# A change to a kernel

A Trainium2 kernel in Tile. Each change is traced through the code before it is run; then its result is given, and at the end why.

## The inputs

From the reference program:

~~~python
D_MODEL = 2048
BATCH = 1
SEQ = 512
DEPTH = 2
DEC_BATCH = 8
DEC_SEQ = 8
PAST_LEN = 2048
PAGE_SIZE = 128
HEAD_DIM = 128
MEM_HEADS = 4
MEM_WIDTH = MEM_HEADS * HEAD_DIM
N_MEM = 256
MIX_WIDTH = D_MODEL - MEM_WIDTH
N_A_LAYERS = DEPTH // 2
N_B_LAYERS = DEPTH - N_A_LAYERS
CONV_CH = MIX_WIDTH
CONV_WIDTH = 31
B_GROUPS = ((128, 1), (512, 4), (2048, 16))
N_GROUPS = len(B_GROUPS)
B_HEADS_PER_GROUP = MIX_WIDTH // (N_GROUPS * HEAD_DIM)
B_HEADS = N_GROUPS * B_HEADS_PER_GROUP
B_OUT = B_HEADS_PER_GROUP * HEAD_DIM
REL_BUCKETS = 32
REL_MAX_DIST = max(w for w, _ in B_GROUPS)
Q_BLOCK = 128
LN_EPS = 1e-5
ALPHA = (2 * DEPTH) ** 0.25
BETA = (8 * DEPTH) ** -0.25
NEG_INF = -1e30
A_IN_WIDTH = 3 * CONV_CH + 2 * MEM_WIDTH
B_IN_WIDTH = B_HEADS * HEAD_DIM + B_OUT + 2 * MEM_WIDTH
kernel_name = 'yoco_conformer_dilated_attn_decoder_step'
_drawn_inputs = setup_inputs
def setup_inputs(seed: int = 0) -> dict:
    key = jax.random.key(seed)
    ks = iter(jax.random.split(key, 32))
    f32 = jnp.float32
    def nrm(shape, scale):
        return jax.random.normal(next(ks), shape, f32) * scale
    kv_scale = jnp.array([1.0, BETA], f32)
    inp = {}
    inp['x_prompt'] = nrm((BATCH, SEQ, D_MODEL), 1.0)
    inp['x_sample'] = nrm((DEC_BATCH, DEC_SEQ, D_MODEL), 1.0)
    inp['state_conv'] = nrm((N_A_LAYERS, DEC_BATCH, CONV_WIDTH - 1, CONV_CH), 0.5)
    for g, (w, _) in enumerate(B_GROUPS):
        inp['state_kv_g%d' % g] = nrm((DEC_BATCH, min(w, PAST_LEN), 2, B_HEADS_PER_GROUP, HEAD_DIM), 1.0) * kv_scale[None, None, :, None, None]
    inp['cache_mem_kv'] = nrm((DEPTH, DEC_BATCH, N_MEM, 2, MEM_HEADS, HEAD_DIM), 1.0) * kv_scale[None, None, None, :, None, None]
    inp['mem_prompt'] = nrm((BATCH, N_MEM, D_MODEL), 1.0)
    inp['a_w_in'] = nrm((N_A_LAYERS, D_MODEL, A_IN_WIDTH), D_MODEL ** -0.5)
    inp['a_w_dw'] = nrm((N_A_LAYERS, CONV_WIDTH, CONV_CH), CONV_WIDTH ** -0.5)
    inp['a_b_dw'] = nrm((N_A_LAYERS, CONV_CH), 0.01)
    inp['a_cn_g'] = 1.0 + nrm((N_A_LAYERS, CONV_CH), 0.01)
    inp['a_cn_b'] = nrm((N_A_LAYERS, CONV_CH), 0.01)
    inp['a_w_out'] = nrm((N_A_LAYERS, CONV_CH + MEM_WIDTH, D_MODEL), (CONV_CH + MEM_WIDTH) ** -0.5 * BETA)
    inp['b_w_in'] = nrm((N_B_LAYERS, D_MODEL, B_IN_WIDTH), D_MODEL ** -0.5)
    inp['b_w_out'] = nrm((N_B_LAYERS, B_OUT + MEM_WIDTH, D_MODEL), (B_OUT + MEM_WIDTH) ** -0.5 * BETA)
    inp['w_kv_shared'] = (nrm((D_MODEL, 2, B_HEADS * HEAD_DIM), D_MODEL ** -0.5) * kv_scale[None, :, None]).reshape(D_MODEL, 2 * B_HEADS * HEAD_DIM)
    inp['w_mem_kv'] = (nrm((DEPTH, D_MODEL, 2, MEM_WIDTH), D_MODEL ** -0.5) * kv_scale[None, None, :, None]).reshape(DEPTH, D_MODEL, 2 * MEM_WIDTH)
    inp['rel_bias'] = nrm((REL_BUCKETS, B_HEADS), 0.5)
    inp['ln_g'] = 1.0 + nrm((DEPTH, D_MODEL), 0.01)
    inp['ln_b'] = nrm((DEPTH, D_MODEL), 0.01)
    return inp
def setup_inputs(seed=0):
    import zlib
    import numpy as np
    out = dict(_drawn_inputs(seed))
    spreads = {}
    factors = {'cache_mem_kv': 5.265,
     'a_b_dw': 8.0,
     'a_cn_g': 8.0,
     'a_cn_b': 8.0,
     'b_w_in': 4.0,
     'b_w_out': 3.917,
     'rel_bias': 8.0,
     'ln_g': 3.924,
     'ln_b': 3.993}
    for name, (base, spread) in spreads.items():
        noise = np.random.default_rng([zlib.crc32(name.encode()), seed]).standard_normal(out[name].shape)
        drawn = base * np.exp(spread * noise) if base else spread * noise
        out[name] = jnp.asarray(drawn.astype(out[name].dtype))
    for name, factor in factors.items():
        out[name] = (out[name] * factor).astype(out[name].dtype)
    return out
~~~

## The kernel

This version passes the check below. Parts that the changes do not touch are left out, as marked.

~~~python
import math
from collections import deque
from contextlib import ExitStack
import numpy as np
import concourse.bass as bass
import concourse.tile as tile
from concourse import mybir
from concourse._compat import with_exitstack
F32 = mybir.dt.float32
F32R = mybir.dt.float32r
AF = mybir.ActivationFunctionType
OP = mybir.AluOpType
AX = mybir.AxisListType
D = 2048
KT = 16
TP, TS = 512, 64
T = TP + TS
NMEM = 256
HD = 128
CH = 1536
NCT = CH // 128
TAPS = 31
HIST = TAPS - 1
# ... lines 24 to 38 left out
def _onehots():
    def vec(js, d):
        js = np.asarray(js)
        row = np.where((js >= 0) & (js <= 128), _bucket(d * np.clip(js, 0, 128)), 32)
# ... lines 43 to 56 left out
@with_exitstack
def trunk(ctx, tc, xt, memt, wm, wa, wao, wb, wbo, cst, scv, kc, rest, mc, relb, oneh,
          o_y, o_cp, o_cs, o_kv, o_kvn, o_kc, o_rest, o_mem):
# ... lines 60 to 66 stand in the diff
    names = [0]
    def u(shape, dt=F32, name="u"):
        names[0] += 1
        return U.tile(list(shape), dt, tag="u", name=f"{name}{names[0]}")
# ... lines 71 to 73 left out
    def at(shape=(128, 512)):
        names[0] += 1
        return psum.tile(list(shape), F32, tag="at", bufs=4, name=f"at{names[0]}")
    def cast(ap):
        return ap.bitcast(F32)
    consts = cpool.tile([128, 128 + 12 * 31 + 3 * 12 + 4 * 16], F32, name="consts")
    nc.scalar.dma_start(consts, cst)
    ident = consts[:, 0:128]
    dw = consts[:, 128:500]
    b_dw, cn_g, cn_b = (consts[:, 500 + 12 * i:512 + 12 * i] for i in range(3))
    lng = [consts[:, 536 + 16 * i:552 + 16 * i] for i in range(2)]
    lnb = [consts[:, 568 + 16 * i:584 + 16 * i] for i in range(2)]
# ... lines 86 to 90 left out
    pe = [cpool.tile([128, 512], F32, name=f"pe{i}") for i in range(2)]
    for t_ in qe + pe:
        nc.gpsimd.memset(t_, 0.0)
# ... lines 94 to 149 stand in the diff
                for _ in ln.popleft():
                    pass
    def run_steps(upto=None):
# ... lines 153 to 190 stand in the diff
        return ps[:, :, 0:n]
    def two(t_, n=288):
        return t_.rearrange("p (c n) -> p c n", c=2)
    chunk_list = []
# ... lines 195 to 201 stand in the diff
    def open_extra():
        scopes["kv"].close()
        scopes["x"] = ExitStack()
        kvp[0] = scopes["x"].enter_context(tc.tile_pool(name="xpool", bufs=7))
    def close_extra():
        scopes["x"].close()
        open_kv()
        cstate["limit"] = len(chunk_list)
# ... lines 210 to 216 stand in the diff
            ctiles[i] = t_
# ... lines 218 to 243 stand in the diff
    def split_f32r(src, shape, name, other=False):
        hi = (extra if other else u)(shape, F32R, name + "h")
        lo = (extra if other else u)(shape, F32R, name + "l")
        nc.scalar.copy(hi, src)
        nc.vector.tensor_tensor(lo, src, cast(hi), op=OP.subtract)
        return hi, lo
    def load_mem():
        his, los = [], []
        raw = []
        def ld(j):
            r = u([128, 2, NMEM], name="memraw")
            nc.sync.dma_start(r, memt[:, 2 * j:2 * j + 2, :])
            raw.append(r)
        def sp(j):
            h, l = split_f32r(raw[j], [128, 2, NMEM], "mem")
            for a in range(2):
                his.append(h[:, a, :])
                los.append(l[:, a, :])
        return ld, sp, his, los
    def mem_kv_units(l, his, los, kt, vt):
        def evac(e):
            def f(ps):
                h = e % 4
                if e < 4:
                    if h % 2 == 0:
                        kt[h] = u([128, 2, NMEM], name="mk")
                        kt[h + 1] = kt[h][:, 1, :]
                        kt[h] = kt[h][:, 0, :]
                    t_ = kt[h]
                else:
                    t_ = u([128, NMEM], name="mkv")
                nc.scalar.copy(t_, ps[:, 0, :NMEM])
                nc.gpsimd.dma_start(o_mem[l, e], t_)
                if e >= 4:
                    if h % 2 == 0:
                        vt[h] = u([128, 2, 2, HD], name="mv")
                        vt[h + 1] = vt[h][:, 1]
                        vt[h] = vt[h][:, 0]
                    def tr():
                        p = at()
                        for a in range(2):
                            nc.tensor.transpose(p[:, a * 128:(a + 1) * 128], t_[:, a * 128:(a + 1) * 128], ident)
                        nc.scalar.copy(vt[h], p[:, 0:256].rearrange("p (a d) -> p a d", a=2))
                        yield
                    lanes[0].append(tr())
            return f
        for e in range(8):
            add_unit(Unit(wm[l, e], KT, his, los, [(0, NMEM)], evac(e)))
    def colsum(s):
        ps = []
        for c in range(2):
            p = at()
            nc.tensor.matmul(p[:, :288], ones, s[:, c * 288:(c + 1) * 288], start=True, stop=True)
            ps.append(p)
        return ps
    def mem_prompt(q, kt, vt, h, sink):
        for half in range(2):
            lg = at()
            for a in range(2):
                t0 = (half * 2 + a) * 128
                nc.tensor.matmul(lg[:, a * 256:(a + 1) * 256], q[:, t0:t0 + 128], kt, start=True, stop=True)
# ... lines 305 to 307 left out
            for a in range(2):
                nc.scalar.activation(P[:, a * 256:(a + 1) * 256], lg[:, a * 256:(a + 1) * 256], AF.Exp,
                                     bias=nm[:, a:a + 1], accum_out=sm[:, a:a + 1])
            nc.vector.reciprocal(rs, sm)
# ... lines 312 to 318 stand in the diff
                    nc.tensor.transpose(pt[:, kk * 256 + a * 128:kk * 256 + a * 128 + 128],
# ... lines 320 to 332 stand in the diff
        yield
        p = at()
        nc.tensor.transpose(p[:, 0:128], ob, ident)
        for h2 in range(2):
            sink(pair * 2 + h2, TP, TS, p[:, h2 * 64:(h2 + 1) * 64])
        yield
    def mem_sample(qs, pair, sink):
        Q = qe[pair]
        for h2 in range(2):
            nc.vector.tensor_copy(diag(Q, h2 * 2, 2), qs[h2].rearrange("p (a b s) -> p a b s", a=2, b=4))
        lg = at()
# ... lines 344 to 357 left out
        acc = None
# ... lines 359 to 363 left out
        acc = at()
        for kk in range(2):
            cv = chunk_next().rearrange("p (r d) -> p r d", d=HD)
            for b in range(4):
                for g in range(4):
                    nc.tensor.matmul(acc[32 * g:32 * g + 32, 0:128],
                                     pe[kk][:, g * 128 + b * 32:g * 128 + b * 32 + 32], cv[:, g * 4 + b, :],
                                     start=(kk == 0 and b == 0), stop=(kk == 1 and b == 3),
                                     tile_position=(0, 32 * g))
# ... lines 373 to 377 left out
        return bass.AP(tensor=t_.tensor, offset=t_.offset + off, ap=ap)
# ... lines 379 to 391 left out
        for p_ in range(2):
# ... lines 393 to 436 left out
    xh, xl = [None] * KT, [None] * KT
# ... lines 438 to 442 left out
        xh[k], xl[k] = split_f32r(xraw.pop(k), [128, T], "x")
    kmem, vmem = [None] * 4, [None] * 4
    mem_kv_units(0, memh, meml, kmem, vmem)
    n_memkv = len(steps)
    for k in range(KT):
        hooks.setdefault(2 * k, []).append(lambda k=k: ld_x(k))
        hooks.setdefault(2 * k + 2 if k < 15 else 31, []).append(lambda k=k: sp_x(k))
    convs = [None] * NCT
    cvs1 = u([128, T], name="cvs1")
    cps = cpool.tile([128, NCT, HIST], F32, name="cps")
    sg = {}
    def ev_gb(j):
        def f(ps):
            sg[j] = u([128, T], name="sg")
            nc.scalar.activation(sg[j][:, 0:TP].rearrange("p (c n) -> p c n", c=2), cols(ps, 256), AF.Sigmoid)
            nc.scalar.activation(sg[j][:, TP:T], ps[:, 1, 256:320], AF.Sigmoid)
        return f
    def ev_ga(j):
# ... lines 461 to 468 stand in the diff
            nc.vector.tensor_tensor(es[:, :, HIST:], ps[:, 1, 256:320].rearrange("p (b s) -> p b s", b=8),
                                    g[:, TP:].rearrange("p (b s) -> p b s", b=8), op=OP.mult)
            nc.gpsimd.dma_start(o_cs[j], es)
            nc.scalar.copy(cps[:, j, :], ep[:, TP:TP + HIST])
            cv = convs[j] = u([128, T], name="conv")
            cs = cv[:, TP:].rearrange("p (b s) -> p b s", b=8)
            def first():
                nc.vector.tensor_scalar(cv[:, 0:TP], ep[:, 0:TP], dw[:, j * 31:j * 31 + 1], b_dw[:, j:j + 1],
                                        op0=OP.mult, op1=OP.add)
                nc.vector.tensor_scalar(cs, es[:, :, 0:8], dw[:, j * 31:j * 31 + 1], b_dw[:, j:j + 1],
                                        op0=OP.mult, op1=OP.add)
# ... lines 480 to 486 left out
            def acc():
# ... lines 488 to 494 left out
    cath, catl = {}, {}
    def ev_qm(h):
        def f(ps):
            t_ = qm[h] = u([128, T], name="qm")
            nc.scalar.activation(two(t_), cols(ps), AF.Copy, scale=SCALE)
        return f
    def ev_gate(dst, h, after=None):
        def f(ps):
            t_ = dst[h] = u([128, T], name="gt")
            nc.scalar.activation(two(t_), cols(ps), AF.Silu)
            if after:
                after(h)
        return f
    def m_sink(gates, outs, base):
        def f(h, t0, n, src):
            if outs[h] is None:
                outs[h] = u([128, T], name="mo")
            nc.vector.tensor_tensor(outs[h][:, t0:t0 + n], src, gates[h][:, t0:t0 + n], op=OP.mult)
        return f
    def mem_tasks(q, kt, vt, gates, outs, base):
        sink = m_sink(gates, outs, base)
        def t1():
            for h in range(4):
                yield from mem_prompt(q[h], kt[h], vt[h], h, sink)
        def t2():
            for p_ in range(2):
                yield from mem_sample([q[p_ * 2 + i][:, TP:T] for i in range(2)], p_, sink)
        lanes[0].append(t1())
        lanes[1].append(t2())
    def cat_split(outs, base):
# ... lines 525 to 531 stand in the diff
        seq += [("gb", j), ("ga", j)]
        if j == 2:
            seq += [("qm", i) for i in range(4)]
        if j == 3:
            seq += [("gm", i) for i in range(4)]
        if j == 3:
            seq.append(None)
    for it in seq:
        if it is None:
            n_mem = len(steps)
            continue
        kind, j = it
        row, ev, ch = {"gb": (GB, ev_gb, CPS), "ga": (GA, ev_ga, CPS), "qm": (QM, ev_qm, C576),
# ... lines 545 to 552 stand in the diff
        ps = colsum(cvs1)
        cst_["mean"] = u([128, T], name="mean")
        for c in range(2):
            nc.vector.tensor_scalar(cst_["mean"][:, c * 288:(c + 1) * 288], ps[c][:, :288], 1.0 / CH, None, op0=OP.mult)
    def conv_center(j):
        nc.vector.tensor_tensor(convs[j], convs[j], cst_["mean"], op=OP.subtract)
        sq = u([128, T], name="sq")
# ... lines 560 to 562 left out
        else:
            nc.vector.tensor_tensor(cst_["s2"], cst_["s2"], sq, op=OP.add)
    def rstd_of(ps, n):
        st = u([128, T], name="std")
# ... lines 567 to 574 left out
        nc.vector.tensor_tensor(z, z, cst_["rstd"], op=OP.mult)
        nc.scalar.activation(z, z, AF.Silu, bias=cn_b[:, j:j + 1], scale=cn_g[:, j:j + 1])
        nc.vector.tensor_tensor(z, z, gt[j], op=OP.mult)
        cath[j], catl[j] = split_f32r(z, [128, T], "cat", j in (6, 7, 8))
# ... lines 579 to 583 left out
    n_gate = len(steps)
    rr = [None] * KT
    ln = {}
    def ev_out(e, xhs, xls, key):
        st = ln.setdefault(key, {})
        def f(ps):
            r = rr[e] = u([128, T], name="r")
            nc.vector.scalar_tensor_tensor(two(r), two(cast(xhs[e])), ALPHA, cols(ps), op0=OP.mult, op1=OP.add)
            nc.vector.scalar_tensor_tensor(r, cast(xls[e]), ALPHA, r, op0=OP.mult, op1=OP.add)
            if e == 0:
                ps_ = colsum(r)
                st["shift"] = u([128, T], name="shift")
                for c in range(2):
                    nc.vector.tensor_scalar(st["shift"][:, c * 288:(c + 1) * 288], ps_[c][:, :288], 1.0 / 128, None,
                                            op0=OP.mult)
            nc.vector.tensor_tensor(r, r, st["shift"], op=OP.subtract)
            sq = u([128, T], name="sq")
            nc.scalar.activation(sq, r, AF.Square)
            if e == 0:
                st["s1"] = u([128, T], name="s1")
                nc.vector.tensor_copy(st["s1"], r)
                st["s2"] = sq
            else:
                nc.vector.tensor_tensor(st["s1"], st["s1"], r, op=OP.add)
                nc.vector.tensor_tensor(st["s2"], st["s2"], sq, op=OP.add)
        return f
    def ln_stats(key):
        st = ln[key]
        p1 = colsum(st["s1"])
        p2 = colsum(st["s2"])
        m = st["mean"] = u([128, T], name="mean")
        v = u([128, T], name="var")
        for c in range(2):
            s = slice(c * 288, (c + 1) * 288)
            nc.vector.tensor_scalar(m[:, s], p1[c][:, :288], 1.0 / D, None, op0=OP.mult)
            nc.scalar.activation(v[:, s], m[:, s], AF.Square)
            nc.vector.scalar_tensor_tensor(v[:, s], p2[c][:, :288], 1.0 / D, v[:, s], op0=OP.mult, op1=OP.subtract)
# ... lines 621 to 632 stand in the diff
        def __init__(self, d, order):
# ... lines 634 to 644 stand in the diff
        hooks.setdefault(n_out - 17 + 2 * j, []).append(lambda j=j: sp_mem1(j))
    kmem1, vmem1 = [None] * 4, [None] * 4
# ... lines 647 to 656 stand in the diff
    oo = [None] * 4
    def cls_view(t_):
        return t_.rearrange("p (r c i) -> p r c i", r=4, c=2)
    def ps_cls(ps):
        return cols(ps, 256).rearrange("p c (i r) -> p r c i", r=4)
    def ev_q(g, h):
        pr, h2 = divmod(h, 2)
        def f(ps):
            if pr not in qn:
                qn[pr] = u([128, 3, 2, TS], name="qn")
            t_ = q_[g, h] = u([128, TP], name="q")
            for r in range(4):
                nc.scalar.activation(cls_view(t_)[:, r], ps_cls(ps)[:, r], AF.Copy, scale=SCALE)
            nc.vector.tensor_scalar(qn[pr][:, g, h2, :], ps[:, 1, 256:320], SCALE, None, op0=OP.mult)
        return f
    def ev_kv(kind, g, h):
        pr, h2 = divmod(h, 2)
# ... lines 674 to 698 left out
        bias = {}
# ... lines 700 to 705 left out
        acc = None
# ... lines 707 to 763 left out
    def sample_keys(pr):
        L = [u([128, n], name="L") for n in (320, 512, 512, 512)]
        sres[pr] = L
        for i, (c0, n) in enumerate(((0, 320), (320, 512), (832, 512), (1344, 512))):
            nc.sync.dma_start(L[i], tl_[pr, :, c0:c0 + n])
        for g in range(3):
            nc.vector.tensor_copy(diag(qe[g]), qn[pr][:, g].rearrange("p h (a b s) -> p (h a) b s", a=2, b=4))
        mx = small(4, "mx")
        sres[pr, "mx"] = mx
        yield
        for i in (1, 2, 3):
            g = 1 if i == 1 else 2
            lg = at()
            for b in range(4):
                ck = chunk_next().rearrange("p (g n) -> p g n", g=4)
                for rg in range(4):
                    nc.tensor.matmul(lg[32 * rg:32 * rg + 32, :], qe[g][:, rg * 128 + b * 32:rg * 128 + b * 32 + 32],
                                     ck[:, rg, :], start=(b == 0), stop=(b == 3), tile_position=(0, 32 * rg))
                if b < 3:
                    yield
            nc.vector.tensor_tensor_reduce(L[i], lg, L[i], scale=1.0, scalar=LOWEST, op0=OP.add, op1=OP.max,
                                           accum_out=mx[:, i:i + 1])
            yield
    def sample_rest(pr):
# ... lines 788 to 790 left out
        for b in range(4):
            for rg in range(4):
                nc.tensor.matmul(lg[32 * rg:32 * rg + 32, 0:128], qe[0][:, rg * 128 + b * 32:rg * 128 + b * 32 + 32],
                                 ck[:, rg * 4 + b, :], start=(b == 0), stop=False, tile_position=(0, 32 * rg),
                                 skip_group_check=True)
        for g in range(3):
            for rg in range(4):
                h2, bh = divmod(rg, 2)
                nc.tensor.matmul(lg[32 * rg:32 * rg + 32, 128 + 64 * g:192 + 64 * g],
                                 qn[pr][:, g, h2, bh * 32:bh * 32 + 32], kn[pr][:, h2, g, :],
                                 start=False, stop=(g == 2), tile_position=(0, 32 * rg), skip_group_check=True)
        nc.vector.tensor_tensor_reduce(L[0], lg[:, 0:320], L[0], scale=1.0, scalar=LOWEST, op0=OP.add, op1=OP.max,
                                       accum_out=mx[:, 0:1])
        nm, sm, rs = small(1), small(4), small(1)
        nc.vector.reduce_max(nm, mx[:, 0:4], axis=AX.X, negate=True)
        for i in range(4):
# ... lines 807 to 849 stand in the diff
            cv = chunk_next().rearrange("p (r d) -> p r d", d=HD)
            for b in range(4):
# ... lines 852 to 862 stand in the diff
                yield
    def chain(f, *tasks):
        def g(ps):
            f(ps)
# ... lines 867 to 950 stand in the diff
        bg.append((1.3, lambda j=j: conv_center(j)))
    bg.append((0.9, conv_rstd))
# ... lines 953 to 963 stand in the diff
        xh[k] = xl[k] = None
# ... lines 965 to 996 stand in the diff
    import concourse.bacc as _bacc
    from concourse.bass_utils import run_bass_kernel_spmd as _run
# ... lines 999 to 1005 left out
    xt = np.ascontiguousarray(x.reshape(T, KT, 128).transpose(2, 1, 0))
    memt = np.ascontiguousarray(a["mem_prompt"].reshape(NMEM, KT, 128).transpose(2, 1, 0))
    wm = np.stack([slabs(a["w_mem_kv"][l]) for l in range(2)])
    wa = slabs(a["a_w_in"][0])
    wao = a["a_w_out"][0]
    wao = slabs(np.concatenate([wao[CH:], wao[:CH]], 0))
    wb = np.concatenate([slabs(a["b_w_in"][0]), slabs(a["w_kv_shared"])], 0)
    wbo = a["b_w_out"][0]
    wbo = slabs(np.concatenate([wbo[512:], wbo[:512]], 0))
# ... lines 1015 to 1020 left out
    scv = np.zeros((NCT, 128, 8, HIST + 8), f4)
# ... lines 1022 to 1029 left out
    kc = np.empty((2, 26, 128, 2048), f4)
# ... lines 1031 to 1037 left out
    rest = np.ascontiguousarray(a["state_kv_g2"].reshape(8, 128, 16, 1024)[:, :, 8:]).reshape(32, 128, 2048)
    mc = np.empty((2, 2, 4, 128, 2048), f4)
    for l in range(2):
        m = split_heads(a["cache_mem_kv"][l])
        mk = m[:, 0].reshape(2, 2, 2, 2, 2, NMEM, HD)
        mc[l, :, 0:2] = mk.transpose(0, 3, 6, 1, 2, 4, 5).reshape(2, 2, 128, 2048)
        mv = m[:, 1].reshape(2, 2, 2, 4, 2, 128, HD)
# ... lines 1045 to 1061 left out
    cs = r["o_cs"][..., 8:].transpose(2, 3, 0, 1).reshape(1, 8, HIST, CH)
# ... lines 1063 to 1094 left out
~~~

## The check

Each version is built for the chip and then run in the instruction-level simulator with its race detector on. The run must end, and the outputs must be finite and agree with the reference within bounds. A version can fail by a data race, a semaphore race, a deadlock, NaN or inf, wrong values, a read of memory that it has not written, or a refusal by the build. The simulator fills memory that was never written with NaN and refuses most reads of bytes that still belong to an earlier tile. Tile gives a tile its slot at its first write; tiles of one tag take their slots in the order in which the code first writes them, while other ready work may be reordered; a deadlock over slots is found when the kernel is built.

## Change 1, to the kernel above

~~~diff
--- before.py
+++ after.py
@@ -60,7 +60,7 @@
     nc = tc.nc
     ctx.enter_context(tc.manual_schedule())
     cpool = ctx.enter_context(tc.tile_pool(name="cpool", bufs=1))
-    U = ctx.enter_context(tc.tile_pool(name="upool", bufs=65))
+    U = ctx.enter_context(tc.tile_pool(name="upool", bufs=67))
     wpool = ctx.enter_context(tc.tile_pool(name="wpool", bufs=1))
     spool = ctx.enter_context(tc.tile_pool(name="spool", bufs=24))
     psum = ctx.enter_context(tc.tile_pool(name="psum", bufs=1, space=bass.MemoryType.PSUM))
@@ -94,56 +94,75 @@
     def diag(t_, lo=0, n=4):
         return bass.AP(tensor=t_.tensor, offset=t_.offset + lo * 128,
                        ap=[list(t_.ap[0]), [128, n], [40, 4], [1, 8]])
+    scopes = {}
     class Unit:
-        def __init__(self, slab, nk, hi, lo, chunks, evac, need=None):
+        def __init__(self, slab, nk, hi, lo, chunks, evac, ready=None, keep=False, cost=0.3):
             self.slab, self.nk, self.hi, self.lo = slab, nk, hi, lo
-            self.chunks, self.evac, self.need = chunks, evac, need
-    steps = []
+            self.chunks, self.evac, self.ready, self.keep, self.cost = chunks, evac, ready, keep, cost
+    steps, quarters, halves = [], [], []
     raws, splits = {}, {}
-    state = dict(dma=0, split=0, pos=0)
+    state = dict(dma=0, split=0, pos=0, avail=0.0, extra=0.0)
     lanes = [deque(), deque(), deque()]
     bg = deque()
-    bgq = [1.6]
     hooks = {}
-    halves = []
-    def add_unit(un):
-        un.first = len(steps)
+    def add_quarters(un):
+        un.q0 = len(quarters)
         for q in range(un.nk // 4):
             if q % 2 == 0:
                 halves.append((un, q // 2))
-            steps.append((un, q, len(halves) - 1))
+            quarters.append((un, q, len(halves) - 1))
+    def add_unit(un):
+        add_quarters(un)
+        n = un.nk // 4
+        for q in range(n):
+            steps.append((un, q, range(len(un.chunks)), q == n - 1))
+    def add_two(ua, ub):
+        for un in (ua, ub):
+            un.keep = True
+            add_quarters(un)
+        n = ua.nk // 4
+        for c in range(2):
+            for un in (ua, ub):
+                for q in range(n):
+                    steps.append((un, q, [c], q == n - 1 and c == 1))
     def issue_dma(upto):
         while state["dma"] < min(upto, len(halves)):
             i = state["dma"]
             un, h = halves[i]
-            r = wpool.tile([128, 1024], F32, tag="raw", bufs=2, name=f"raw{i}")
+            if "s" in scopes and i % 3:
+                r = scopes["s"][1].tile([128, 1024], F32, tag="raws", bufs=4, name=f"raw{i}")
+            else:
+                r = wpool.tile([128, 1024], F32, tag="raw", bufs=2, name=f"raw{i}")
             nc.sync.dma_start(r, un.slab[:, h * 1024:(h + 1) * 1024])
             raws[i] = r
             state["dma"] += 1
     def issue_split(upto):
-        while state["split"] < min(upto, len(steps)):
+        while state["split"] < min(upto, len(quarters)):
             i = state["split"]
-            un, q, hidx = steps[i]
+            un, q, hidx = quarters[i]
             issue_dma(hidx + 1)
             r = raws[hidx][:, (q % 2) * 512:(q % 2) * 512 + 512]
-            hi = wpool.tile([128, 512], F32R, tag="wh", bufs=4, name=f"wh{i}")
-            lo = wpool.tile([128, 512], F32R, tag="wl", bufs=4, name=f"wl{i}")
+            if un.keep:
+                hi, lo = u([128, 512], F32R, "keep"), u([128, 512], F32R, "keep")
+            else:
+                hi = wpool.tile([128, 512], F32R, tag="wh", bufs=4, name=f"wh{i}")
+                lo = wpool.tile([128, 512], F32R, tag="wl", bufs=4, name=f"wl{i}")
             nc.scalar.copy(hi, r)
             nc.vector.tensor_tensor(lo, r, cast(hi), op=OP.subtract)
             splits[i] = (hi, lo)
             state["split"] += 1
+            state["avail"] -= 0.6
     def stage_lanes():
         for ln in lanes:
             if ln:
                 try:
-                    next(ln[0])
+                    state["avail"] -= next(ln[0]) or 0.0
                 except StopIteration:
                     ln.popleft()
-    def run_bg(quota):
-        while bg and quota > 0:
-            c, f = bg.popleft()
-            f()
-            quota -= c
+    def one_bg():
+        c, f = bg.popleft()
+        f()
+        state["avail"] -= c
     def drain(lane=None):
         for ln in (lanes if lane is None else [lanes[lane]]):
             while ln:
@@ -153,38 +172,42 @@
         upto = len(steps) if upto is None else upto
         while state["pos"] < upto:
             i = state["pos"]
-            un, q, hidx = steps[i]
-            if q == 0:
-                if un.need:
-                    un.need()
+            un, q, cs, last = steps[i]
+            if not hasattr(un, "ps"):
                 names[0] += 1
                 un.ps = psum.tile([128, 2, 512], F32, tag="pp", bufs=2, name=f"pp{names[0]}")
-            issue_split(i + 1)
-            issue_dma(hidx + 2)
-            hi, lo = splits.pop(i)
+            qi = un.q0 + q
+            issue_split(qi + 1)
+            issue_dma(quarters[qi][2] + (6 if "s" in scopes else 2))
+            hi, lo = splits[qi]
             for kk in range(4):
                 k = q * 4 + kk
+                if un.ready:
+                    for c in cs:
+                        un.ready(k, c)
                 w = (hi[:, kk * 128:(kk + 1) * 128], lo[:, kk * 128:(kk + 1) * 128])
                 for a, (wi, xs) in enumerate(((0, un.hi), (0, un.lo), (1, un.hi))):
-                    for c, (c0, n) in enumerate(un.chunks):
+                    for c in cs:
+                        c0, n = un.chunks[c]
                         nc.tensor.matmul(un.ps[:, c, :n], w[wi], xs[k][:, c0:c0 + n],
                                          start=(k == 0 and a == 0), stop=(k == un.nk - 1 and a == 2))
+            state["avail"] += sum(un.chunks[c][1] for c in cs) * 12 / 2400 + state["extra"]
             for f in hooks.pop(i, []):
                 f()
-            issue_split(i + 3)
-            if i and steps[i - 1][0] is not un:
-                prev = steps[i - 1][0]
-                if prev.evac:
-                    prev.evac(prev.ps)
-                    prev.evac = None
+            issue_split(max(v.q0 + w_ for v, w_, _, _ in steps[i:i + 3]) + 1)
+            if i and steps[i - 1][3]:
+                finish_evac()
             stage_lanes()
-            run_bg(bgq[0])
+            state["avail"] = min(state["avail"], 4.0)
+            while bg and state["avail"] > 0:
+                one_bg()
             state["pos"] += 1
     def finish_evac():
         un = steps[state["pos"] - 1][0]
         if un.evac:
             un.evac(un.ps)
             un.evac = None
+            state["avail"] -= un.cost
     C576 = [(0, 288), (288, 288)]
     CPS = [(0, 256), (256, 320)]
     def cols(ps, n=288):
@@ -195,7 +218,6 @@
     cstate = dict(load=0, use=0, limit=8)
     ctiles = {}
     kvp = [None]
-    scopes = {}
     def open_kv():
         scopes["kv"] = ExitStack()
         kvp[0] = scopes["kv"].enter_context(tc.tile_pool(name="kvpool", bufs=2))
@@ -210,7 +232,7 @@
     def chunk_next():
         while cstate["load"] < min(cstate["use"] + 2, cstate["limit"]):
             i = cstate["load"]
-            src, dst = chunk_list[i]
+            src = chunk_list[i]
             names[0] += 1
             t_ = kvp[0].tile([128, 2048], F32, tag="kv", bufs=2, name=f"kv{i}")
             nc.gpsimd.dma_start(t_, src)
@@ -218,26 +240,19 @@
             cstate["load"] += 1
         i = cstate["use"]
         t_ = ctiles.pop(i)
-        if chunk_list[i][1] is not None:
-            nc.gpsimd.dma_start(chunk_list[i][1], t_)
         cstate["use"] += 1
         return t_
-    for p_ in range(2):
-        for c in range(4):
-            chunk_list.append((mc[0, p_, c], None))
+    for l_ in range(2):
+        for p_ in range(2):
+            for c in range(4):
+                chunk_list.append(mc[l_, p_, c])
     for p_ in range(2):
         for c in list(range(1, 13)) + [0] + list(range(13, 26)):
-            chunk_list.append((kc[p_, c], o_kc[p_, c]))
-    for p_ in range(2):
-        for c in range(4):
-            chunk_list.append((mc[1, p_, c], None))
-    rest_pos = [0]
-    def copy_rest(n):
-        for _ in range(n):
-            if rest_pos[0] < 32:
-                i = rest_pos[0]
-                nc.gpsimd.dma_start(o_rest[i], rest[i])
-                rest_pos[0] += 1
+            chunk_list.append(kc[p_, c])
+    copies = [(o_rest[i], rest[i]) for i in range(32)] + [(o_kc[p_, c], kc[p_, c]) for p_ in range(2) for c in range(26)]
+    def copy_some():
+        if copies:
+            nc.gpsimd.dma_start(*copies.pop(0))
     def extra(shape, dt, name):
         names[0] += 1
         return kvp[0].tile(list(shape), dt, tag="x", name=f"{name}{names[0]}")
@@ -312,7 +327,7 @@
             for a in range(2):
                 nc.vector.tensor_scalar(P[:, a * 256:(a + 1) * 256], P[:, a * 256:(a + 1) * 256],
                                         rs[:, a:a + 1], None, op0=OP.mult)
-            yield
+            yield 1.2
             pt = at()
             for a in range(2):
                 for kk in range(2):
@@ -320,13 +335,13 @@
                                         P[:, a * 256 + kk * 128:a * 256 + kk * 128 + 128], ident)
             PT = u([128, 512], name="mpt")
             nc.scalar.copy(PT, pt)
-            yield
+            yield 0.0
             o = at()
             for kk in range(2):
                 nc.tensor.matmul(o[:, 0:256], vt[:, kk, :], PT[:, kk * 256:(kk + 1) * 256],
                                  start=(kk == 0), stop=(kk == 1))
             sink(h, half * 256, 256, o[:, 0:256])
-            yield
+            yield 0.35
     def rows_out(acc, rs, sink, pair):
         ob = u([128, 128], name="ob")
         nc.vector.tensor_scalar(ob, acc[:, 0:128], rs, None, op0=OP.mult)
@@ -461,8 +476,8 @@
         def f(ps):
             ep = u([128, HIST + TP], name="ep")
             es = u([128, 8, HIST + 8], name="es")
-            nc.gpsimd.memset(ep[:, 0:HIST], 0.0)
-            nc.gpsimd.dma_start(es, scv[j])
+            nc.vector.memset(ep[:, 0:HIST], 0.0)
+            nc.sync.dma_start(es, scv[j])
             g = sg.pop(j)
             nc.vector.tensor_tensor(ep[:, HIST:].rearrange("p (c n) -> p c n", c=2), cols(ps, 256),
                                     g[:, 0:TP].rearrange("p (c n) -> p c n", c=2), op=OP.mult)
@@ -525,7 +540,7 @@
         for h in range(len(outs)):
             cath[base + h], catl[base + h] = split_f32r(outs[h], [128, T], "cat")
             outs[h] = None
-    hooks.setdefault(3, []).append(lambda: lanes[2].append(bias_task()))
+    hooks.setdefault(n_memkv + 2, []).append(lambda: lanes[2].append(bias_task()))
     GA, GB, GT, QM, GM = 0, 12, 24, 36, 40
     seq = []
     for j in range(NCT):
@@ -545,8 +560,6 @@
                        "gm": (GM, lambda h: ev_gate(gm, h), C576)}[kind]
         add_unit(Unit(wa[row + j], KT, xh, xl, ch, ev(j)))
     n_seq = len(steps)
-    for i in range(n_memkv, n_seq, 5):
-        hooks.setdefault(i, []).append(lambda: copy_rest(1))
     gt = [None] * NCT
     cst_ = {}
     def conv_mean():
@@ -621,12 +634,12 @@
             nc.scalar.activation(v[:, s], v[:, s], AF.Sqrt, bias=eps, scale=1.0)
         nc.vector.reciprocal(v, v)
         st["rstd"] = v
-    def ln_apply(key, e, l):
+    def ln_apply(key, e, l, s):
         st = ln[key]
         r = rr[e]
-        nc.vector.tensor_tensor(r, r, st["mean"], op=OP.subtract)
-        nc.vector.tensor_tensor(r, r, st["rstd"], op=OP.mult)
-        nc.scalar.activation(r, r, AF.Identity, bias=lnb[l][:, e:e + 1], scale=lng[l][:, e:e + 1])
+        nc.vector.tensor_tensor(r[:, s], r[:, s], st["mean"][:, s], op=OP.subtract)
+        nc.vector.tensor_tensor(r[:, s], r[:, s], st["rstd"][:, s], op=OP.mult)
+        nc.scalar.activation(r[:, s], r[:, s], AF.Identity, bias=lnb[l][:, e:e + 1], scale=lng[l][:, e:e + 1])
         return r
     klist = [12, 13, 14, 15] + list(range(12))
     class Late:
@@ -634,11 +647,12 @@
             self.d, self.order = d, order
         def __getitem__(self, k):
             return self.d[self.order[k]]
+    def cat_ready(k, c):
+        while klist[k] not in cath:
+            one_bg()
     for e in range(KT):
-        add_unit(Unit(wao[e], KT, Late(cath, klist), Late(catl, klist), C576, ev_out(e, xh, xl, "a")))
+        add_unit(Unit(wao[e], KT, Late(cath, klist), Late(catl, klist), C576, ev_out(e, xh, xl, "a"), cat_ready, cost=3.3))
     n_out = len(steps)
-    for i in range(n_seq, n_out, 6):
-        hooks.setdefault(i, []).append(lambda: copy_rest(1))
     ld_mem1, sp_mem1, memh1, meml1 = load_mem()
     for j in range(8):
         hooks.setdefault(n_out - 20 + 2 * j, []).append(lambda j=j: ld_mem1(j))
@@ -647,10 +661,20 @@
     mem_kv_units(1, memh1, meml1, kmem1, vmem1)
     n_fill = len(steps)
     yh, yl = [None] * KT, [None] * KT
-    def ln_a(e):
-        r = ln_apply("a", e, 0)
-        yh[e], yl[e] = split_f32r(r, [128, T], "y")
-        rr[e] = None
+    ydone = set()
+    def ln_a(e, c):
+        s = slice(c * 288, (c + 1) * 288)
+        r = ln_apply("a", e, 0, s)
+        if c == 0:
+            yh[e], yl[e] = u([128, T], F32R, "yh"), u([128, T], F32R, "yl")
+        nc.scalar.copy(yh[e][:, s], r[:, s])
+        nc.vector.tensor_tensor(yl[e][:, s], r[:, s], cast(yh[e])[:, s], op=OP.subtract)
+        ydone.add((e, c))
+        if c == 1:
+            rr[e] = None
+    def y_ready(k, c):
+        while not (ydone >= ({(k, 0), (k, 1)} if c is None else {(k, c)})):
+            one_bg()
     B_Q, B_GT, B_QM, B_GM, B_K, B_V = 0, 12, 16, 20, 24, 36
     q_, k_, v_ = {}, {}, {}
     qn, kn, vn = {}, {}, {}
@@ -807,43 +831,22 @@
             nc.scalar.activation(L[i], L[i], AF.Exp, bias=nm, accum_out=sm[:, i:i + 1])
         nc.vector.reduce_sum(rs, sm[:, 0:4], axis=AX.X)
         nc.vector.reciprocal(rs, rs)
-        yield
-        pv = at()
+        yield 1.0
         pw = at()
-        nvt = u([128, 512], name="nvt")
         nwt = u([128, 256], name="nwt")
-        for h2 in range(2):
-            src = vn[pr][:, h2].rearrange("p g n -> p (g n)")
-            nc.tensor.transpose(pv[:, h2 * 128:(h2 + 1) * 128], src[:, 0:128], ident)
-            nc.tensor.transpose(pv[0:64, 256 + h2 * 128:256 + (h2 + 1) * 128], src[:, 128:192], ident)
         nc.tensor.transpose(pw[:, 0:128], L[0][:, 128:256], ident)
         nc.tensor.transpose(pw[0:64, 128:256], L[0][:, 256:320], ident)
-        nc.vector.tensor_copy(nvt[:, 0:256], pv[:, 0:256])
-        nc.vector.tensor_copy(nvt[0:64, 256:512], pv[0:64, 256:512])
         nc.vector.tensor_copy(nwt[:, 0:128], pw[:, 0:128])
         nc.vector.tensor_copy(nwt[0:64, 128:256], pw[0:64, 128:256])
         nc.gpsimd.dma_start(o_kvn[0, pr], kn[pr].rearrange("p h g n -> p (h g n)"))
-        nc.gpsimd.dma_start(o_kvn[1, pr], vn[pr].rearrange("p h g n -> p (h g n)"))
-        yield
         acc = at()
-        for rg in range(4):
-            h2 = rg // 2
-            o = acc[32 * rg:32 * rg + 32, 0:128]
-            nc.tensor.matmul(o, nwt[:, rg * 32:rg * 32 + 32], nvt[:, h2 * 128:(h2 + 1) * 128],
-                             start=True, stop=False, tile_position=(0, 32 * rg), skip_group_check=True)
-        for rg in range(4):
-            h2 = rg // 2
-            o = acc[32 * rg:32 * rg + 32, 0:128]
-            nc.tensor.matmul(o, nwt[0:64, 128 + rg * 32:128 + rg * 32 + 32],
-                             nvt[0:64, 256 + h2 * 128:256 + (h2 + 1) * 128],
-                             start=False, stop=False, tile_position=(0, 32 * rg), skip_group_check=True)
         blocks = [L[0][:, 0:128]] + [L[i][:, c * 128:(c + 1) * 128] for i in (1, 2, 3) for c in range(4)]
         def weights(i):
             pt = at()
             nc.tensor.transpose(pt[:, 0:128], blocks[i], ident)
             nc.vector.tensor_copy(diag(pe[i % 2]), pt[:, 0:128].rearrange("p (g b s) -> p g b s", g=4, b=4))
         weights(0)
-        yield
+        yield 0.8
         for i in range(13):
             if i < 12:
                 weights(i + 1)
@@ -852,11 +855,34 @@
                 for rg in range(4):
                     nc.tensor.matmul(acc[32 * rg:32 * rg + 32, 0:128],
                                      pe[i % 2][:, rg * 128 + b * 32:rg * 128 + b * 32 + 32], cv[:, rg * 4 + b, :],
-                                     start=False, stop=(i == 12 and b == 3), tile_position=(0, 32 * rg),
+                                     start=(i == 0 and b == 0), stop=False, tile_position=(0, 32 * rg),
                                      skip_group_check=True)
-            yield
+            yield 0.25
+        while not vdone[pr]:
+            yield 0.0
+        pv = at()
+        nvt = u([128, 512], name="nvt")
+        for h2 in range(2):
+            src = vn[pr][:, h2].rearrange("p g n -> p (g n)")
+            nc.tensor.transpose(pv[:, h2 * 128:(h2 + 1) * 128], src[:, 0:128], ident)
+            nc.tensor.transpose(pv[0:64, 256 + h2 * 128:256 + (h2 + 1) * 128], src[:, 128:192], ident)
+        nc.vector.tensor_copy(nvt[:, 0:256], pv[:, 0:256])
+        nc.vector.tensor_copy(nvt[0:64, 256:512], pv[0:64, 256:512])
+        nc.gpsimd.dma_start(o_kvn[1, pr], vn[pr].rearrange("p h g n -> p (h g n)"))
+        yield 0.7
+        for rg in range(4):
+            h2 = rg // 2
+            nc.tensor.matmul(acc[32 * rg:32 * rg + 32, 0:128], nwt[:, rg * 32:rg * 32 + 32],
+                             nvt[:, h2 * 128:(h2 + 1) * 128],
+                             start=False, stop=False, tile_position=(0, 32 * rg), skip_group_check=True)
+        for rg in range(4):
+            h2 = rg // 2
+            nc.tensor.matmul(acc[32 * rg:32 * rg + 32, 0:128], nwt[0:64, 128 + rg * 32:128 + rg * 32 + 32],
+                             nvt[0:64, 256 + h2 * 128:256 + (h2 + 1) * 128],
+                             start=False, stop=True, tile_position=(0, 32 * rg), skip_group_check=True)
         yield from rows_out(acc, rs, o_sink, pr)
         del sres[pr], qn[pr], kn[pr], vn[pr]
+    vdone = [False, False]
     def every(n, gen):
         for _ in gen:
             for _ in range(n):
@@ -867,84 +893,75 @@
             for lane, t_ in tasks:
                 lanes[lane].append(t_)
         return g
-    def add_b(row, ev, ch=CPS):
-        add_unit(Unit(wb[row], KT, yh, yl, ch, ev))
-    spill = tc.dram_tile([4, 128, 512], F32, name="spill")
-    def spill_mem():
-        for i in range(2):
-            nc.gpsimd.dma_start(spill[i], bass.AP(tensor=kmem1[2 * i].tensor, offset=kmem1[2 * i].offset,
-                                                  ap=[list(kmem1[2 * i].ap[0]), [1, 512]]))
-            nc.gpsimd.dma_start(spill[2 + i], bass.AP(tensor=vmem1[2 * i].tensor, offset=vmem1[2 * i].offset,
-                                                      ap=[list(vmem1[2 * i].ap[0]), [1, 512]]))
-    def fetch_mem():
-        for i in range(2):
-            t_ = u([128, 2, NMEM], name="mk")
-            nc.sync.dma_start(t_.rearrange("p a n -> p (a n)"), spill[i])
-            v = u([128, 2, 2, HD], name="mv")
-            nc.sync.dma_start(v.rearrange("p a b d -> p (a b d)"), spill[2 + i])
-            for a in range(2):
-                kmem1[2 * i + a] = t_[:, a, :]
-                vmem1[2 * i + a] = v[:, a]
+    def mark(pr):
+        vdone[pr] = True
+        yield 0.0
     qmb, gmb, mob, gtb = [None] * 4, [None] * 4, [None] * 4, [None] * 4
-    for pr in range(2):
-        for h in (2 * pr, 2 * pr + 1):
-            for g in range(3):
-                ev = ev_q(g, h)
-                if h % 2 and g == 2:
-                    ev = chain(ev, (1, every(3, sample_keys(pr))))
-                add_b(B_Q + g * 4 + h, ev)
-        for h in (2 * pr, 2 * pr + 1):
-            for kind, row in ((0, B_K), (1, B_V)):
-                for g in range(3):
-                    ev = ev_kv(kind, g, h)
-                    if kind == 1 and g == 2:
-                        ts = [(0, prompt_attn(h))]
-                        if h % 2:
-                            ts.append((1, every(2, sample_rest(pr))))
-                        ev = chain(ev, *ts)
-                    add_b(row + g * 4 + h, ev)
     def ev_qmb(h):
         def f(ps):
             t_ = qmb[h] = u([128, T], name="qmb")
             nc.scalar.activation(two(t_), cols(ps), AF.Copy, scale=SCALE)
         return f
+    def start_mem(ps):
+        ev_gate(gmb, 3)(ps)
+        mem_tasks(qmb, kmem1, vmem1, gmb, mob, 4)
+    def unit_b(row, ev, ch=CPS):
+        return Unit(wb[row], KT, yh, yl, ch, ev, (lambda k, c: y_ready(k, c if ch is C576 else None)), cost=0.2)
+    add_two(*(unit_b(B_QM + h, ev_qmb(h), C576) for h in range(2)))
+    for h in range(2, 4):
+        add_unit(unit_b(B_QM + h, ev_qmb(h), C576))
     for h in range(4):
-        add_b(B_QM + h, ev_qmb(h), C576)
+        add_unit(unit_b(B_GM + h, start_mem if h == 3 else ev_gate(gmb, h), C576))
+    for pr in range(2):
+        hs = (2 * pr, 2 * pr + 1)
+        for h in hs:
+            for g in range(3):
+                ev = ev_q(g, h)
+                if h % 2 and g == 2:
+                    ev = chain(ev, (1, every(2, sample_keys(pr))))
+                add_unit(unit_b(B_Q + g * 4 + h, ev))
+        for h in hs:
+            for g in range(3):
+                ev = ev_kv(0, g, h)
+                if h % 2 and g == 2:
+                    ev = chain(ev, (1, every(2 - pr, sample_rest(pr))))
+                add_unit(unit_b(B_K + g * 4 + h, ev))
+        for h in hs:
+            for g in range(3):
+                ev = ev_kv(1, g, h)
+                if g == 2:
+                    ev = chain(ev, (0, prompt_attn(h)))
+                    if h % 2:
+                        ev = chain(ev, (2, mark(pr)))
+                add_unit(unit_b(B_V + g * 4 + h, ev))
     for h in range(4):
-        ev = ev_gate(gmb, h)
-        if h == 3:
-            def start_mem(ps, ev=ev):
-                ev(ps)
-                fetch_mem()
-                mem_tasks(qmb, kmem1, vmem1, gmb, mob, 4)
-            add_b(B_GM + h, start_mem, C576)
-        else:
-            add_b(B_GM + h, ev, C576)
-    for h in range(4):
-        add_b(B_GT + h, ev_gate(gtb, h), C576)
+        add_unit(unit_b(B_GT + h, ev_gate(gtb, h), C576))
     n_b = len(steps)
-    for i in range(n_fill, n_b, 16):
-        hooks.setdefault(i, []).append(lambda: copy_rest(1))
     order_b = [4, 5, 6, 7, 0, 1, 2, 3]
     for e in range(KT):
-        add_unit(Unit(wbo[e], 8, Late(cath, order_b), Late(catl, order_b), C576, ev_out(e, yh, yl, "b")))
+        add_unit(Unit(wbo[e], 8, Late(cath, order_b), Late(catl, order_b), C576, ev_out(e, yh, yl, "b"), cost=3.3))
     n_end = len(steps)
-    open_kv()
+    def temp_pool():
+        es_ = ExitStack()
+        scopes["s"] = (es_, es_.enter_context(tc.tile_pool(name="spool2", bufs=4)))
+    for i in range(n_memkv, n_out, 3):
+        hooks.setdefault(i, []).append(copy_some)
+    temp_pool()
     for j in range(2):
         ld_mem(j)
     issue_dma(1)
     for j in range(2, 8):
         ld_mem(j)
-    issue_dma(2)
+    issue_dma(4)
     for j in range(8):
         sp_mem(j)
         if j == 1:
             issue_split(1)
     run_steps(n_memkv)
-    bgq[0] = 1.9
-    run_steps(n_mem)
+    scopes.pop("s")[0].close()
+    open_kv()
+    run_steps(n_mem + 1)
     mem_tasks(qm, kmem, vmem, gm, mo, NCT)
-    run_steps(n_seq)
     run_steps(n_seq + 1)
     bg.append((1.0, conv_mean))
     for j in range(NCT):
@@ -953,11 +970,10 @@
     drain()
     cat_split(mo, NCT)
     open_extra()
-    run_steps(n_gate)
-    finish_evac()
-    run_bg(1e9)
+    run_steps(n_gate + 4)
+    while bg:
+        one_bg()
     nc.gpsimd.dma_start(o_cp, cps)
-    bgq[0] = 1.0
     run_steps(n_out)
     finish_evac()
     for k in range(KT):
@@ -965,32 +981,29 @@
     cath.clear()
     catl.clear()
     close_extra()
-    bg.append((2.0, lambda: ln_stats("a")))
-    for e in range(KT):
-        bg.append((2.0, lambda e=e: ln_a(e)))
-    bgq[0] = 1.1
-    run_steps(n_fill)
-    finish_evac()
-    run_bg(1e9)
-    drain()
-    spill_mem()
-    kmem1[:] = [None] * 4
-    vmem1[:] = [None] * 4
-    bgq[0] = 1.5
+    bg.append((3.0, lambda: ln_stats("a")))
+    for c in range(2):
+        for e in range(KT):
+            bg.append((1.05, lambda e=e, c=c: ln_a(e, c)))
+    state["extra"] = 0.3
+    run_steps(n_fill + 16)
+    while bg:
+        one_bg()
+    state["extra"] = 0.0
     run_steps(n_b)
     finish_evac()
-    run_bg(1e9)
+    while copies:
+        copy_some()
     drain()
     for h in range(4):
         nc.vector.tensor_tensor(oo[h], oo[h], gtb[h], op=OP.mult)
     cat_split(oo, 0)
     cat_split(mob, 4)
-    copy_rest(32)
     run_steps(n_end)
     finish_evac()
     ln_stats("b")
     for e in range(KT):
-        r = ln_apply("b", e, 1)
+        r = ln_apply("b", e, 1, slice(0, T))
         nc.sync.dma_start(o_y[e], r)
     scopes["kv"].close()
 def kernel(**inputs):
~~~

### Trace

1. The diff, in order.
- `upool` goes from 65 to 67 buffers. `Unit` gains `ready`, `keep` and `cost`, and `steps` splits into `steps` and `quarters`. `add_two` keeps its weight halves in tag `u`.
- `issue_dma` may place slabs in the new pool `spool2` (tag `raws`, 4 slots of 4096 B). Background work is metered by `state["avail"]`.
- The chunk order becomes mc[0], mc[1], kc. The o_kc copies become DRAM-to-DRAM entries of `copies`.
- The `ep` memset moves to VectorE and the `es` load to sync. The bias task hook moves.
- `ln_apply` takes a slice, and `ln_a` runs by column halves with `cat_ready`/`y_ready` guards.
- `sample_rest` defers its V part and holds `acc`. `vdone`/`mark` appear, the spill is removed, the B units are reordered, and the driver sequence changes.

2. Space. Each `u` slot is 576*4 = 2304 B, so 67 slots take 154368 and growth is 4608 B. wpool: 8192+8192+8192 = 24576. consts: 600*4 = 2400. pe: 4096. cps: 1440. kvpool: 16384. Taking three qe tiles (`qe[0..2]` are used) adds 6144. This gives 209408 of the about 208 KiB that the Trainium skill's SBUF page gives as usable. `ones` (about 512) and 24 small spool slots leave roughly 2 KiB. The lines for `ones` and spool shapes are left out. `spool2` is 4*4096 = 16384, equal to kvpool, and closes before `open_kv`. The printed sum fits.

3. Does every quarter get its weights? Unit 0 has quarters 0..3, with `qi = un.q0 + q`. In `add_two`, the sequence is ua c=0 q0..3, ub c=0, ua c=1, ub c=1. The third group rereads `splits[qi]`, which is no longer popped, and the tiles are `keep` tiles in `u`. The other units use the 4-deep wh/wl tags and read each split once. Lookahead covers three steps; with four slots the current quarter stays live. Start flags are per chunk (`k == 0 and a == 0`) and the chunks occupy separate banks of the two-bank `pp`. Two `pp` buffers serve ua and ub. The evac flag is true only at c=1, q=3, and ua's evac runs while ub's last chunk proceeds. Closed.

4. Closing `spool2`. At step 31, `quarters[31][2]` is 15, so `issue_dma(21)` has loaded halves 0..20. Splits reach quarter 33, which is half 16. Halves 17, 19 and 20 (`i % 3` nonzero) lie in `raws` and are still unread when `scopes.pop("s")[0].close()` runs; `open_kv()` then takes that space. Does a chunk overwrite them? Half 20 holds quarters 40 and 41, split around step 39. The first `chunk_next` comes from `mem_sample`, after `run_steps(n_mem + 1)`. `None` enters `seq` after j = 3, so n_mem = 32 + (8+8)*4 = 96. The reads are written well before any kv write, and Tile's access history orders that later write after them. Whether the builder objects to a read after the pool's close is not shown; this stays a risk.

5. Slots of `u` in the fill. Costs: a step adds 256*12/2400 + 0.3 = 1.58, a split takes 0.6 and an evac 0.3. Starting from 4.0 - 3.3 = 0.7, step 1 runs `ln_stats`, step 3 the first `ln_a`, and about step 20 the sixteenth c=0 item. Demand then: rr 16, yh/yl 32, mean and rstd 2, memh1/meml1 16, mk 2, for 68 against 67; the evac of e=4 adds mkv and mv, 70. Does this lock?

6. The memh1 tiles free only after the last fill unit. However, `ln_a(e, 1)` first-writes nothing: it works on `r` in place and on the existing `yh[e]`, `yl[e]`. Each such item frees one rr tile. If the writer of `yl[15]` waits for a slot, `ln_a(0, 1)` is ready work needing no slot, and the stated rule lets ready work pass. Its release serves `yl[15]`; fifteen more follow for mkv and mv. The keep tiles come after. Under strict program order on VectorE it would lock, and the kernel does enter `tc.manual_schedule()`, whose effect is not printed. This is the tightest point.

7. Are y halves written before being read? C576 units ask `{(k, c)}` and CPS units both halves; `one_bg()` runs until that holds. The bg order is `ln_stats`, 16 of c=0, then 16 of c=1, and the driver empties bg after `n_fill + 16`. `cat_ready` likewise pulls conv items until `klist[k]` is in `cath`; the indices 12..15 come first, from `cat_split`. No empty-deque pop follows.

8. Deferred V part. `acc` opens with `start=(i == 0 and b == 0)` for each rg. By the Trainium skill's PSUM page this clears only the written quadrant of the bank, and the four rg groups use different quadrants. Later matmuls accumulate, and the last nwt matmul has `stop=True`; `rows_out` reads after it. The i loop does not need V. `nwt` rows 64..127 of its second half are never read, since `nwt[0:64, ...]` is used.

9. Can `while not vdone[pr]` spin for ever in `drain()`? `mark(1)` enters lane 2 at the evac of the last V unit, on the first B_GT step, and `stage_lanes` advances it then; 16 such steps precede `drain()`. Lane 2's bias task was drained earlier. The flag is set in time.

10. Chunk order. Lane 1 runs layer 0 `mem_sample`, then layer 1's from `start_mem` (queued before any `sample_keys`), then kc: 1..12 by keys, 0 by rest, 13..25 by values. The list order agrees, and `limit` 8 covers mc[0] before `close_extra`. qe/pe writes stay in one lane.

11. Copies: 32 + 52 = 84. Hooks from n_memkv to n_out cover (32+12+16)*4 = 240 steps, giving 80; `while copies` sends the last four. Sources are inputs. The `ep` memset on VectorE into SBUF fp32 is legal.

12. Weighing. Values, accumulation flags and orders close. The riskiest new access is the `u` demand of 70 against 67 in the fill, closed by `ln_a(e, 1)` needing no new slot; after it comes the late read of `spool2`, written before any chunk. A strict in-order build would turn the first into a slot deadlock. The forecast is a narrow pass.

Verdict before the run: it passes the check (chance of passing: 54 in 100).

### Result

The version deadlocked.

~~~text
DeadlockException: Deadlock detected!
Tile raw149_10335 (needed by I-10336, InstDMACopy from kernel.py::136) is waiting for a slot of tag 'raw' of pool 'wpool' (bufs=2); all of that tag's slots are held by raw147_10243, raw148_10290.
Tile yl501_10239 (needed by I-10241, InstTensorTensor from kernel.py::671) is waiting for a slot of tag 'u' of pool 'upool' (bufs=67); all of that tag's slots are held by mean462_9783, memh421_9191, memh427_9264, memh430_9329, memh436_9403, memh439_9467, memh445_9541, memh448_9606, memh453_9677, meml422_9192, meml428_9265, meml431_9330, meml437_9404, meml440_9468, meml446_9542, meml449_9607, meml454_9678, mk469_9877, mk486_10069, r383_7826, r390_7959, r393_8085, r396_8212, r399_8338, r402_8464, r405_8591, r408_8717, r411_8843, r414_8970, r418_9098, r425_9232, r434_9371, r443_9509, r451_9645, r [cut]
If the tiles on a line above must be live at the same time, raise bufs= for their tag or give some of them another tag.
  line 1070, in kernel: with tile.TileContext(nc) as tc:
~~~

## Trying a fix

Steps 5 and 6 found it: `yl501`, wanted at line 671, is `yl[15]`, the 68th tile for the 67 slots of `u`. `ln_a(0, 1)`, which would free an `r` tile, stands behind it on VectorE. `raw149` waits for splits likely queued there too. The holder list is cut.

~~~diff
--- before.py
+++ after.py
@@ -983,7 +983,6 @@
     close_extra()
     bg.append((3.0, lambda: ln_stats("a")))
-    for c in range(2):
-        for e in range(KT):
-            bg.append((1.05, lambda e=e, c=c: ln_a(e, c)))
+    for c, e in sorted(((c, e) for c in range(2) for e in range(KT)), key=lambda t: t[1] + 8 * t[0]):
+        bg.append((1.05, lambda e=e, c=c: ln_a(e, c)))
     state["extra"] = 0.3
     run_steps(n_fill + 16)
~~~

Eight first halves run, then first and second halves alternate, so `r` tiles are released before the last `yh`/`yl` pairs. Recounted demand in the fill peaks near 62 of 67, including `mkv` and `mv`. All first halves still precede the first layer B unit, and no space is added. The remaining risk lies later: with `L`, q, k, v and `mo` tiles live in layer B, partly in left-out lines, a second slot deadlock could have been hidden. Chance of passing: 64 in 100.

The patched version passed the check.

The run confirms that the new order leaves no slot deadlock and that no second fault stood behind it; the patched version was not run on a chip. The peak near 62 was counted, not measured. The patch cures the fault: `r` slots free sooner while `bufs=67` stays. It gives up part of the first-half pass: the last `c == 0` item now comes 23rd, not 16th, still ahead of layer B. No printed line asks for another mend.

## Why change 1 failed

The deciding rule, borne out by the message, is that under `tc.manual_schedule()` later work of the same engine does not get past the waiting first write, so the slot it needs must not come from work that stands behind it on that engine. The kernel enters `tc.manual_schedule()`. Before the change `ln_a` treated a whole row and dropped its `r` before the next row, so each row raised the demand on `u` by one tile net, within 65.

On a chip. The build stops while the instructions are being ordered, so no program exists and nothing reaches a chip.

The trace in hindsight. Step 6 went wrong. Step 5 had the exact count, but step 6 closed it with "`ln_a(0, 1)` is ready work needing no slot", taking "may be reordered" as a promise. The printed `ctx.enter_context(tc.manual_schedule())` spoke against relying on that, as the step itself noted.

Step 5's 70 came too late to matter: the `mkv` and `mv` of e=4 are created after the write that blocked. Step 12 repeated the false closure.

The late read of `spool2` in step 4 was no fault for this check: the patched version keeps those lines and passed.

To carry over. When a change splits a loop into two passes so that an old tile dies only in the second, count the tag's live tiles at the end of the first pass. If the count exceeds `bufs`, do not rely on later work of the same engine overtaking the blocked first write, above all under `tc.manual_schedule()`.
